# A change to a kernel

A Trainium2 kernel in Tile. Each change is traced through the code before it is run; then its result is given, and at the end why.

## The inputs

From the reference program:

~~~python
D_MODEL = 1024
BATCH = 1
SEQ = 1024
DEPTH = 1
DEC_BATCH = 1
DEC_SEQ = 64
PAST_LEN = 256
CHUNK = 64
D_MIX = D_MODEL
ATTN_WIDTH = D_MIX // 2
HEAD_DIM = 64
N_HEADS = ATTN_WIDTH // HEAD_DIM
N_KV_HEADS = 2
Q_PER_KV = N_HEADS // N_KV_HEADS
WINDOW = 128
WIN_CHUNKS = WINDOW // CHUNK
SSM_WIDTH = D_MIX - ATTN_WIDTH
SSM_GROUP = 16
SSM_GROUPS = SSM_WIDTH // SSM_GROUP
SSM_STATE = 64
D_FF = -(-8 * D_MODEL // (3 * 256)) * 256
PROJ_Q = N_HEADS * HEAD_DIM
PROJ_KV = N_KV_HEADS * HEAD_DIM
D_IN_PROJ = PROJ_Q + 2 * PROJ_KV + SSM_WIDTH
DN_ALPHA = (2.0 * DEPTH) ** 0.25
DN_BETA = (8.0 * DEPTH) ** -0.25
LN_EPS = 1e-5
NEG_INF = -1e30
kernel_name = "hymba_swa_sink_s5_deepnorm_stream_step"
~~~

The reference program's inputs, by name, type and shape:

~~~text
x_prompt: float32 [1, 1024, 1024]
x_sample: float32 [1, 64, 1024]
cache_win_k: float32 [1, 1, 128, 2, 64]
cache_win_v: float32 [1, 1, 128, 2, 64]
state_ssm_re: float32 [1, 1, 32, 64]
state_ssm_im: float32 [1, 1, 32, 64]
ln_in_g: float32 [1024]
ln_in_b: float32 [1024]
w_in: float32 [1, 1024, 1280]
attn_sinks: float32 [1, 8]
ssm_lambda_re: float32 [1, 32, 64]
ssm_lambda_im: float32 [1, 32, 64]
ssm_log_step: float32 [1, 32]
ssm_b_re: float32 [1, 32, 64, 16]
ssm_b_im: float32 [1, 32, 64, 16]
ssm_c_re: float32 [1, 32, 16, 64]
ssm_c_im: float32 [1, 32, 16, 64]
ssm_d: float32 [1, 512]
w_glu: float32 [1, 512, 512]
b_glu: float32 [1, 512]
w_out: float32 [1, 1024, 1024]
ln1_g: float32 [1, 1024]
ln1_b: float32 [1, 1024]
w_gate_up: float32 [1, 1024, 5632]
w_down: float32 [1, 2816, 1024]
ln2_g: float32 [1, 1024]
ln2_b: float32 [1, 1024]
~~~

## The kernel

This version passes the check below. Parts that the changes do not touch are left out, as marked.

~~~python
import math
from contextlib import ExitStack
import concourse.bass as bass
import concourse.tile as tile
from concourse import mybir
from concourse._compat import with_exitstack
from concourse.masks import make_identity
F32 = mybir.dt.float32
F32R = mybir.dt.float32r
BF16 = mybir.dt.bfloat16
I32 = mybir.dt.int32
AF = mybir.ActivationFunctionType
ALU = mybir.AluOpType
PSUM = bass.MemoryType.PSUM
DRAM = bass.MemoryType.DRAM
T = 1088
NS = 64
KT = 136
D = 1024
NKT = 8
DFF_T = 22
ALPHA = 2.0 ** 0.25
EPS = 1e-5
NEG = -1.0e30
# ... lines 25 to 92 stand in the diff
        k0, k1 = LN_TILES[i]
# ... lines 94 to 100 stand in the diff
        V.tensor_scalar(st[0:n, 14:15], st[0:n, 13:14], EPS, None, op0=ALU.add)
        P_.tensor_tensor(st[0:n, 15:16], st[0:n, 14:15], nhalf[0:n, 0:1], op=ALU.pow)
        V.tensor_scalar(st[0:n, 16:17], st[0:n, 12:13], st[0:n, 15:16], -1.0, op0=ALU.mult, op1=ALU.mult)
        S_.activation(x[0:n, 0:D], x[0:n, 0:D], AF.Identity, bias=st[0:n, 16:17], scale=st[0:n, 15:16])
        P_.tensor_tensor(x[0:n, 0:D], x[0:n, 0:D], gb[0:n, 0:D], op=ALU.mult)
        V.tensor_tensor(x[0:n, 0:D], x[0:n, 0:D], bb[0:n, 0:D], op=ALU.add)
        for hf in range(2):
            pt = PB(f"lnp{i}_{hf}")
            for j in range(4):
                PE.transpose(pt[:, j * n:(j + 1) * n], x[0:n, (4 * hf + j) * 128:(4 * hf + j + 1) * 128], ident[0:n, 0:n])
            src = pt[:, 0:4 * n].rearrange("p (j s k) -> p j s k", j=4, s=8)
            h = xh[hf].rearrange("p j (s k) -> p j s k", s=8)[:, :, :, k0:k1]
# ... lines 113 to 120 stand in the diff
        eng.tensor_tensor(t1, a_i, b_i, op=ALU.mult)
        eng.tensor_tensor(o_r, t0, t1, op=ALU.subtract)
        eng.tensor_tensor(t0, a_r, b_i, op=ALU.mult)
        eng.tensor_tensor(t1, a_i, b_r, op=ALU.mult)
        eng.tensor_tensor(o_i, t0, t1, op=ALU.add)
    def powers(eng, pr, pi, ncol, tmp):
        for s, n in ((1, 1), (2, 2), (4, 4)):
            ar = pr[:, :, s:s + 1].to_broadcast([128, ncol, n])
            ai = pi[:, :, s:s + 1].to_broadcast([128, ncol, n])
            t0 = tmp[:, 0:ncol * n].rearrange("p (a b) -> p a b", b=n)
            t1 = tmp[:, 256:256 + ncol * n].rearrange("p (a b) -> p a b", b=n)
            cmul(eng, pr[:, :, s + 1:s + 1 + n], pi[:, :, s + 1:s + 1 + n], ar, ai,
                 pr[:, :, 1:1 + n], pi[:, :, 1:1 + n], t0, t1)
    PR = {}
    def ssm_params():
        pt = R(F32, "prm")
# ... lines 137 to 141 left out
        for n in ("lr", "li", "ls"):
            SP.dma_start(c(n), I["ssm_" + n])
        B12 = R(F32, "B12")
        C12 = R(F32, "C12")
        SP.dma_start(B12[:, 0:1024], I["ssm_b12"])
# ... lines 147 to 168 left out
        V.tensor_scalar(n_, n_, 12582912.0, None, op0=ALU.subtract)
# ... lines 170 to 172 left out
        for cc in (C1, C2, C3):
# ... lines 174 to 196 left out
        V.tensor_tensor(den, lr, lr, op=ALU.mult)
# ... lines 198 to 217 left out
        V.tensor_tensor(bb1, b1_, frb, op=ALU.mult)
        V.tensor_tensor(t3, b2_, f2b, op=ALU.mult)
        V.tensor_tensor(bb1, bb1, t3, op=ALU.add)
        V.tensor_tensor(bb2, b2_, frb, op=ALU.mult)
        V.tensor_tensor(t3, b1_, f2b, op=ALU.mult)
        V.tensor_tensor(bb2, bb2, t3, op=ALU.subtract)
# ... lines 224 to 228 left out
        PR.update(pwr=pwr, pwi=pwi, pw2=pw2, bb1=bb1, bb2=bb2, c1=c1, c2=c2)
    SH8 = [128, 8, 8, 16]
    def ssm_we(q):
        gs = slice(8 * q, 8 * q + 8)
# ... lines 233 to 236 left out
        P_.tensor_tensor(w4, PR["pwr"][:, gs, 0:8, None].to_broadcast(SH8), PR["bb1"][:, gs, None, :].to_broadcast(SH8), op=ALU.mult)
        P_.tensor_tensor(t4, PR["pw2"][:, gs, 0:8, None].to_broadcast(SH8), PR["bb2"][:, gs, None, :].to_broadcast(SH8), op=ALU.mult)
        P_.tensor_tensor(we, we, tm, op=ALU.add)
        WET[q] = R(F32, f"WET{q}", 1024)
        for hf in range(2):
            p = PB(f"wep{q}_{hf}")
            for j in range(4):
                g = 4 * hf + j
                PE.transpose(p[:, j * 128:(j + 1) * 128], we[:, g * 128:(g + 1) * 128], ident)
            S_.activation(WET[q][:, hf * 512:(hf + 1) * 512], p, AF.Copy)
    def ssm_k(q):
        if q == 0:
            dt_ = R(F32, "dtl")
            SP.dma_start(dt_[0:16, 512:544], I["ssm_d"])
            PR["dtl"] = dt_[0:16, 0:512].rearrange("p (g c) -> p g c", c=16)
            V.tensor_tensor(PR["dtl"], dt_[0:16, 512:544, None].to_broadcast([16, 32, 16]),
                            ident[0:16, None, 0:16].to_broadcast([16, 32, 16]), op=ALU.mult)
        g0 = 8 * q
        gs = slice(g0, g0 + 8)
        bb1, c1, c2 = PR["bb1"], PR["c1"], PR["c2"]
        ca = R(F32, f"ca{q}", 1024)
        tm = R(F32, f"cat{q}", 1024)
        w4 = ca.rearrange("p (g r c) -> p g r c", g=8, r=8)
        t4 = tm.rearrange("p (g r c) -> p g r c", g=8, r=8)
# ... lines 261 to 267 stand in the diff
            p = PB(f"kp{q}_{hf}")
            for j in range(4):
                g = g0 + 4 * hf + j
                gl = 4 * hf + j
                PE.matmul(p[0:16, j * 128:j * 128 + 16], bb1[:, g, :], c1[:, g, :], start=True, stop=True)
# ... lines 273 to 291 stand in the diff
        S_.activation(h[:, 0:n], w[:, 0:n], AF.Copy)
        V.tensor_tensor(l[:, 0:n], w[:, 0:n], f32(h[:, 0:n]), op=ALU.subtract)
# ... lines 294 to 304 stand in the diff
    def wl_in(m, where="w"):
        return wload(I["w_in"][m].rearrange("p a b -> p (a b)"), f"win{m}", 1024, where)
    def inproj(m, evac, w=None, cs=(0, 1, 2)):
# ... lines 308 to 314 stand in the diff
    def u_proj(q, w=None):
        u = R(F32, f"u{q}")
        inproj(6 + q, lambda c, p: S_.activation(chunk(u, c), p, AF.Copy), w)
# ... lines 318 to 324 stand in the diff
        for r in range(8):
            SP.dma_start(u3[16 * r:16 * r + 16], uscr[q].rearrange("(g c) s k -> s c g k", c=16)[7 - r])
        SP.dma_start(urc[q], u3)
        for jj in range(4):
            p = PB(f"e{q}_{jj}")
            for g2_ in range(2):
                g = 2 * jj + g2_
                PE.matmul(p[:, g2_ * KT:(g2_ + 1) * KT], WET[q][:, g * 128:(g + 1) * 128], u3[:, g, :], start=True, stop=True)
            j = 4 * q + jj
            for ri in range(2):
                for g2_ in range(2):
                    cpy(S_ if ri == g2_ else V, st[64 * g2_:64 * g2_ + 64, ri, j, :], p[64 * ri:64 * ri + 64, g2_ * KT:(g2_ + 1) * KT])
    def ssm_scan():
        st = SX["S"].rearrange("p i j (b m) -> p i j b m", m=8)
        tt = R(F32, "sct")
# ... lines 340 to 342 left out
        ar = A8R[:, None, :, 1:2].to_broadcast(sh)
        ai = A8I[:, None, :, 1:2].to_broadcast(sh)
        for m in range(1, 8):
            V.tensor_tensor(t1, st[:, :, :, :, m - 1], ar, op=ALU.mult)
            V.tensor_tensor(t2, st[:, :, :, :, m - 1], ai, op=ALU.mult)
            V.tensor_tensor(st[:, :, :, :, m], st[:, :, :, :, m], t1, op=ALU.add)
            V.tensor_tensor(st[:, 0, :, :, m], st[:, 0, :, :, m], t2[:, 1], op=ALU.subtract)
            V.tensor_tensor(st[:, 1, :, :, m], st[:, 1, :, :, m], t2[:, 0], op=ALU.add)
        cc = R(F32, "carry")
        C = cc[:, 0:576].rearrange("p (i j b) -> p i j b", i=2, j=16)
        v1 = cc[:, 576:608].rearrange("p (i j) -> p i j", i=2)
        v2 = cc[:, 608:640].rearrange("p (i j) -> p i j", i=2)
        fin = cc[:, 640:704].rearrange("p (x i j) -> p x i j", x=2, i=2)
        h0 = cc[:, 704:736].rearrange("p (i j) -> p i j", i=2)
        SP.dma_start(h0, I["ssm_h0"])
        V.tensor_copy(C[:, :, :, 0], h0)
        V.memset(C[:, :, :, 1], 0.0)
        a64r = A8R[:, None, :, 8].to_broadcast([128, 2, 16])
        a64i = A8I[:, None, :, 8].to_broadcast([128, 2, 16])
        for b in range(17):
            o = fin[:, 0] if b == 0 else C[:, :, :, b + 1]
            V.tensor_tensor(v1, C[:, :, :, b], a64r, op=ALU.mult)
            V.tensor_tensor(v2, C[:, :, :, b], a64i, op=ALU.mult)
            V.tensor_tensor(v1, v1, st[:, :, :, b, 7], op=ALU.add)
# ... lines 367 to 378 stand in the diff
        tz = set_[:, 3, 0:1024].rearrange("p (g x) -> p g x", g=8)
        SP.dma_start(u3, urc[q])
        SP.dma_start(ca, cascr[q])
        SP.dma_start(tz, tscr[:, 8 * q:8 * q + 8, :])
        qt = R(F32, f"qt{q}")
        qu = set_[:, 1]
# ... lines 385 to 387 left out
        js = slice(4 * q, 4 * q + 4)
        pr = A8R[:, js, None, 0:8].to_broadcast(sh)
        pi = A8I[:, js, None, 0:8].to_broadcast(sh)
        cr = C[:, 0, js, 0:17, None].to_broadcast(sh)
        ci = C[:, 1, js, 0:17, None].to_broadcast(sh)
        V.tensor_tensor(Q[:, 0], pr, cr, op=ALU.mult)
        V.tensor_tensor(W[:, 0], pi, ci, op=ALU.mult)
        V.tensor_tensor(Q[:, 1], pr, ci, op=ALU.mult)
# ... lines 396 to 398 left out
        for ri in range(2):
            V.tensor_tensor(Q[:, ri, :, :, 1:8], Q[:, ri, :, :, 1:8], st[:, ri, js, :, 0:7], op=ALU.add)
        qk = qt.rearrange("p (i j k) -> p i j k", i=2, j=4)
        for ri in range(2):
            for g2_ in range(2):
                cpy(S_ if ri == g2_ else P_, hx[64 * ri:64 * ri + 64, :, g2_, :], qk[64 * g2_:64 * g2_ + 64, ri])
        y = R(F32, f"Y{q}")
        y3 = y.rearrange("p (g k) -> p g k", g=8)
        for jj in range(4):
            p = PB(f"y{q}_{jj}")
            for g2_ in range(2):
                g = 2 * jj + g2_
                o = p[:, g2_ * KT:(g2_ + 1) * KT]
                PE.matmul(o, tz[:, g, :], u3[:, g, :], start=True, stop=False)
                PE.matmul(o, ca[:, g, :], hx[:, jj, g2_, :], start=False, stop=True)
            S_.activation(y[:, 2 * jj * KT:2 * (jj + 1) * KT], p[:, 0:2 * KT], AF.Gelu)
        for s in range(8):
            SP.dma_start(yscr[q].rearrange("(g c) s k -> s c g k", c=16)[s], y3[16 * s:16 * s + 16])
    AT = {}
    def k_proj():
        kr = R(F32, "krow")
        AT["k"] = kr
        AT["KH"] = [R(F32R, f"KH{g}") for g in range(2)]
        AT["KL"] = [R(F32R, f"KL{g}") for g in range(2)]
        def ev(c, p):
            k0, k1 = CH[c]
            S_.activation(kr.rearrange("p (k s) -> p s k", s=8)[:, :, k0:k1], p, AF.Copy)
# ... lines 426 to 433 stand in the diff
        for g in range(2):
            a, b = slice(64 * g, 64 * g + 64), slice(64 - 64 * g, 128 - 64 * g)
            S_.activation(kh[g][a, t], src[a], AF.Copy)
            V.tensor_copy(kh[g][b, t], src[a])
            V.tensor_tensor(kl[g][a, t], src[a], f32(kh[g][a, t]), op=ALU.subtract)
            V.tensor_copy(kl[g][b, t], f32(kl[g][a, t]))
    def cache_kv():
# ... lines 441 to 448 stand in the diff
        k_split(ck[:, 0:128], slice(0, 128), AT["CH"], AT["CL"])
        AT["CV"] = ckr[:, 512:768].rearrange("p (g x) -> p g x", g=2)
        v_split(AT["CV"], ck[:, 128:256].rearrange("p (g d) -> p g d", g=2), 128)
        AT["SV"] = ckr[:, 768:1024].rearrange("p (g x) -> p g x", g=2)
    def v_split(dst, src, n):
        S_.activation(dst[0:n, :, 0:64], src, AF.Copy)
        V.tensor_tensor(dst[0:n, :, 64:128], src, f32(dst[0:n, :, 0:64]), op=ALU.subtract)
# ... lines 456 to 463 stand in the diff
        PE.transpose(p[0:64, 0:128], vr[:, 0:64], ident)
        v_split(AT["SV"], p[0:64, 0:128].rearrange("p (g d) -> p g d", g=2), 64)
        for i in range(8):
            p = PB(f"vp{i}")
            PE.transpose(p[:, 0:128], vr[:, 64 + 128 * i:192 + 128 * i], ident)
            v_split(AT["V"][i], p[:, 0:128].rearrange("p (g d) -> p g d", g=2), 128)
    def q_proj(i, w, c_):
        if c_ == 0:
            AT["Q", i], AT["Q", i + 4] = R(F32R, f"Q{i}"), R(F32R, f"Q{i + 4}")
        q0, q1 = AT["Q", i], AT["Q", i + 4]
        def ev(c, p):
            k0, k1 = CH[c]
            for h, qq in ((0, q0), (1, q1)):
                a, b = slice(64 * h, 64 * h + 64), slice(64 - 64 * h, 128 - 64 * h)
                v3 = qq.rearrange("p (k s) -> p s k", s=8)[:, :, k0:k1]
                S_.activation(v3[a], p[a], AF.Copy)
                V.tensor_tensor(v3[b], p[a], f32(v3[a]), op=ALU.subtract)
        inproj(i, ev, w, (c_,))
    mix = {}
    UN = {}
# ... lines 484 to 487 left out
    def at_score(j, g):
        t0, nk = at_base(j)
        if (j, g) == (-1, 0):
# ... lines 491 to 497 stand in the diff
            p = PB(f"s{j}_{g}_{hb}")
            for hh in range(2):
                q = AT["Q", 4 * g + 2 * hb + hh][:, t0:t0 + 128]
                o = p[:, 256 * hh:256 * hh + nk]
                if j < 0:
                    PE.matmul(o[:, 0:128], q, AT["CH"][g], start=True, stop=False)
                    PE.matmul(o[:, 0:128], q, AT["CL"][g], start=False, stop=True)
                    PE.matmul(o[:, 128:192], q, AT["KH"][g][:, 0:64], start=True, stop=False)
                    PE.matmul(o[:, 128:192], q, AT["KL"][g][:, 0:64], start=False, stop=True)
                else:
                    ks = slice(t0 + 128 - nk, t0 + 128)
                    PE.matmul(o, q, AT["KH"][g][:, ks], start=(hh == 0), stop=False, skip_group_check=True)
                    PE.matmul(o, q, AT["KL"][g][:, ks], start=False, stop=False, skip_group_check=True)
            p3 = p.rearrange("p (h k) -> p h k", h=2)
            if j == 0:
                PE.matmul(p3[:, :, 64:128], mind, mrhs[:, :, 1, :], start=False, stop=True, skip_group_check=True)
            elif j > 0:
                PE.matmul(p.rearrange("p (h e k) -> p h e k", h=2, e=4)[:, :, 0:4:3, :], mind, mrhs, start=False, stop=True, skip_group_check=True)
            V.reduce_max(sm[:, 2 * hb:2 * hb + 2], p3[:, :, 0:nk], axis=mybir.AxisListType.X)
            sps.append(p3)
        gs = slice(4 * g, 4 * g + 4)
        negm, es, den = sm[:, 4:8], sm[:, 8:12], sm[:, 12:16]
        V.scalar_tensor_tensor(negm, sm[:, 0:4], -0.125, snk[:, 1, gs], op0=ALU.mult, op1=ALU.min)
        V.tensor_tensor(es, snk[:, 0, gs], negm, op=ALU.add)
        for h in range(4):
            S_.activation(pr[:, 256 * h:256 * h + nk], sps[h // 2][:, h % 2, 0:nk], AF.Exp, bias=negm[:, h:h + 1],
                          scale=0.125, accum_out=sm[:, 16 + h:17 + h])
        S_.activation(es, es, AF.Exp)
        V.tensor_tensor(den, sm[:, 16:20], es, op=ALU.add)
        V.reciprocal(den, den)
        for h in range(4):
            ph = pr[:, 256 * h:256 * h + nk]
            P_.tensor_scalar(ph, ph, den[:, h:h + 1], 0.0, op0=ALU.mult, op1=ALU.add)
# ... lines 531 to 534 left out
    def at_trans(j, g):
        u = UN[j, g]
        u["px"] = []
        for ki, (k0, kn, v) in enumerate(at_keys(j)):
            pt = PB(f"pt{j}_{g}_{ki}")
            for h in range(4):
                PE.transpose(pt[0:kn, 128 * h:128 * h + 128], u["P"][:, 256 * h + k0:256 * h + k0 + kn], ident)
            px = X(F32R, f"px{j}_{g}_{ki}")
            ph, pl = px[0:kn, 0:512], px[0:kn, 512:1024]
            S_.activation(ph, pt[0:kn, :], AF.Copy)
            V.tensor_tensor(pl, pt[0:kn, :], f32(ph), op=ALU.subtract)
            u["px"].append((ph, pl))
    def at_pv(j, g):
        t0, _ = at_base(j)
        kts = at_keys(j)
        op = PB(f"o{j}_{g}")
        for ki, (k0, kn, v) in enumerate(kts):
            ph, pl = UN[j, g]["px"][ki]
# ... lines 553 to 559 stand in the diff
        V.tensor_tensor(sg_, op[0:64, :], sg_, op=ALU.add)
        if g == 1:
            nk_ = 8 if j < 0 else 16
            k0 = t0 // 8
            src = so.rearrange("p (i k s) -> p i s k", i=4, s=8)[:, :, :, 0:nk_]
            h = mix["Ah"].rearrange("p i (s k) -> p i s k", s=8)[:, :, :, k0:k0 + nk_]
            l = mix["Al"].rearrange("p i (s k) -> p i s k", s=8)[:, :, :, k0:k0 + nk_]
            S_.activation(h, src, AF.Copy)
            V.tensor_tensor(l, src, f32(h), op=ALU.subtract)
    YF = {}
    def y_load(q):
        y, h, l = R(F32, f"yf{q}"), R(F32R, f"yh{q}"), R(F32R, f"yl{q}")
        SP.dma_start(y.rearrange("p (s k) -> p s k", s=8), yscr[q])
        S_.activation(h, y, AF.Copy)
        V.tensor_tensor(l, y, f32(h), op=ALU.subtract)
        YF[q] = (y, h, l)
    def glu(m):
        if m == 0:
            mix["Sh"], mix["Sl"] = R4(F32R, "mSh"), R4(F32R, "mSl")
# ... lines 579 to 587 stand in the diff
            h, l = chunk(mix["Sh"][:, m], c), chunk(mix["Sl"][:, m], c)
            S_.activation(h, s3, AF.Copy)
            V.tensor_tensor(l, s3, f32(h), op=ALU.subtract)
    Fr = {}
# ... lines 592 to 598 stand in the diff
            Fr[k] = fb[:, k] if k < 4 else R(F32, f"f{k}")
            SP.dma_start(Fr[k], xscr[k])
    def oproj(m, half, cs):
        h_, l_ = mix["Ah" if half == 0 else "Sh"], mix["Al" if half == 0 else "Sl"]
# ... lines 603 to 609 stand in the diff
            if half == 0:
                V.scalar_tensor_tensor(f, f, ALPHA, p3, op0=ALU.mult, op1=ALU.add)
            else:
                V.tensor_tensor(f, f, p3, op=ALU.add)
    H = {}
    def fm_norm(gi, c, gg, bbias, out):
# ... lines 616 to 618 left out
        nt = R4(F32, f"nt{gi}{c}")
        ta, tb = nt[:, 0], nt[:, 1]
        A = [nt[:, i, 0:n].rearrange("p (s k) -> p s k", s=8) for i in range(4)]
        f = [chunk(Fr[k], c) for k in range(8)]
        for i in range(4):
            (V if i % 2 == 0 else P_).tensor_tensor(A[i], f[2 * i], f[2 * i + 1], op=ALU.add)
        V.tensor_tensor(A[0], A[0], A[1], op=ALU.add)
        P_.tensor_tensor(A[2], A[2], A[3], op=ALU.add)
        V.tensor_tensor(A[0], A[0], A[2], op=ALU.add)
        mu = PB(f"mu{c}")
        PE.matmul(mu[:, 0:n], omean, ta[:, 0:n], start=True, stop=True)
# ... lines 630 to 632 left out
        for i in range(4):
            sq = nt[:, i, 512:512 + n].rearrange("p (s k) -> p s k", s=8)
            S_.activation(A[i], f[2 * i], AF.Square)
            S_.activation(sq, f[2 * i + 1], AF.Square)
            (V if i % 2 == 0 else P_).tensor_tensor(A[i], A[i], sq, op=ALU.add)
        V.tensor_tensor(A[0], A[0], A[1], op=ALU.add)
        P_.tensor_tensor(A[2], A[2], A[3], op=ALU.add)
        V.tensor_tensor(A[0], A[0], A[2], op=ALU.add)
        nj = -(-n // 128)
        va = PB(f"va{c}")
# ... lines 643 to 649 stand in the diff
            w = min(128, n - 128 * j)
            V.tensor_scalar(rs[0:w, j:j + 1], va[0:w, j:j + 1], EPS, None, op0=ALU.add)
            P_.tensor_tensor(rs[0:w, 4 + j:5 + j], rs[0:w, j:j + 1], nhalf[0:w, 0:1], op=ALU.pow)
            V.tensor_scalar(dg[0:w, 128 * j:128 * j + w], ident[0:w, 0:w], rs[0:w, 4 + j:5 + j], None, op0=ALU.mult)
            PE.matmul(rp[:, 128 * j:128 * j + w], ones[0:w, :], dg[0:w, 128 * j:128 * j + w], start=True, stop=True)
        rstd = rp[:, 0:n].rearrange("p (s k) -> p s k", s=8)
        for k in range(8):
            V.scalar_tensor_tensor(f[k], f[k], gg[:, k:k + 1], rstd, op0=ALU.mult, op1=ALU.mult)
            (P_ if k % 2 else V).tensor_scalar(f[k], f[k], bbias[:, k:k + 1], None, op0=ALU.add)
            out(c, k, f[k])
    def ln1_out(c, k, f):
        if (k, "h") not in H:
            if k == 0:
                hb = R4(F32R, "hb")
                H["b"] = [hb[:, i] for i in range(4)]
            H[k, "h"], H[k, "l"] = (H["b"][2 * k], H["b"][2 * k + 1]) if k < 2 else (R(F32R, f"hh{k}"), R(F32R, f"hl{k}"))
        h, l = chunk(H[k, "h"], c), chunk(H[k, "l"], c)
        S_.activation(h, f, AF.Copy)
        V.tensor_tensor(l, f, f32(h), op=ALU.subtract)
    def ln2_out(c, k, f):
        k0, k1 = CH[c]
        SP.dma_start(O["y"].rearrange("a p (s k) -> a p s k", s=8)[k, :, :, k0:k1], f)
    ACT_ = {}
    def gu_load(m):
        if m % 2 == 0:
            ACT_["t"] = R4(F32R, f"act{m // 2}")
        t_ = ACT_["t"]
        ACT_[m] = (t_[:, 2 * (m % 2)], t_[:, 2 * (m % 2) + 1])
        ACT_["w", m] = [wload(I["w_gu"][2 * m + i].rearrange("p a b -> p (a b)"), f"wgu{m}_{i}", 1024, X if i else "w") for i in range(2)]
    def gu_mm(m, c):
        ws = ACT_["w", m]
        ah, al = ACT_[m]
# ... lines 682 to 691 stand in the diff
        h, l = chunk(ah, c), chunk(al, c)
        S_.activation(h, s3, AF.Copy)
        V.tensor_tensor(l, s3, f32(h), op=ALU.subtract)
    def gate_up(m):
        gu_load(m)
        for c in range(3):
            gu_mm(m, c)
    def dn_load(m0, nb, mo, where="w"):
        return wload(I["w_dn"][mo, :, m0:m0 + nb, :], f"wd{m0}_{mo}", nb * 128, where)
    def down(m0, nb, first, mo, w, cs=(0, 1, 2)):
# ... lines 702 to 708 stand in the diff
            if first:
                V.scalar_tensor_tensor(f, f, ALPHA, p3, op0=ALU.mult, op1=ALU.add)
            else:
                V.tensor_tensor(f, f, p3, op=ALU.add)
# ... lines 713 to 779 left out
    m0 = 0
    blocks = []
    for nb in FF_BLOCKS:
        blocks.append((m0, nb))
        m0 += nb
    done = 2
    for bi, (m0, nb) in enumerate(blocks):
        ahead = m0 + nb + (1 if bi + 1 < len(blocks) else 0)
        while done < ahead:
            gate_up(done)
            done += 1
        if bi + 1 < len(blocks):
            for mo in range(8):
                down(m0, nb, bi == 0, mo, dn_load(m0, nb, mo))
        else:
            RW = lambda dt, name: R(dt, name, 1024)
            wd = [dn_load(m0, nb, mo, "w" if mo < 2 else (X if mo < 4 else RW)) for mo in range(8)]
            order = (1, 2, 0)
            for i, c in enumerate(order):
                for mo in range(8):
                    down(m0, nb, False, mo, wd[mo], (c,))
# ... lines 801 to 806 stand in the diff
}
def _prepare(inp):
    import numpy as np
    import ml_dtypes
    a = {}
    x = np.concatenate([inp["x_sample"][0], inp["x_prompt"][0]], 0).reshape(KT, 8, D)
    a["xt"] = np.concatenate([x[k0:k1].transpose(1, 0, 2).reshape(-1, D) for k0, k1 in LN_TILES], 0)
    a["ln_in_g"] = inp["ln_in_g"].reshape(1, D)
    a["ln_in_b"] = inp["ln_in_b"].reshape(1, D)
    w = inp["w_in"][0]
    heads = [w[:, 64 * h:64 * h + 64] for h in range(8)]
    cols = [np.concatenate([heads[i], heads[i + 4]], 1) for i in range(4)]
    cols += [w[:, 512:640], w[:, 640:768]] + [w[:, 768 + 128 * i:896 + 128 * i] for i in range(4)]
    a["w_in"] = np.stack([c.reshape(8, 128, 128).transpose(1, 0, 2) for c in cols])
    a["w_glu"] = inp["w_glu"][0].reshape(4, 128, 4, 128).transpose(2, 1, 0, 3)
    wo = inp["w_out"][0]
    rows = np.concatenate([np.concatenate([wo[64 * i:64 * i + 64], wo[64 * (i + 4):64 * (i + 4) + 64]], 0) for i in range(4)] + [wo[512:]], 0)
# ... lines 824 to 827 left out
    a["b_glu"] = inp["b_glu"][0].reshape(4, 128).T
    for n in ("ln1_g", "ln1_b", "ln2_g", "ln2_b"):
        v = inp[n]
        a[n] = v.reshape(8, 128).T
    a["sinks"] = np.broadcast_to(inp["attn_sinks"][0].reshape(1, 8), (128, 8))
    ck = inp["cache_win_k"][0, 0].reshape(128, 128)
# ... lines 834 to 857 left out
def _finish(r):
# ... lines 859 to 861 left out
    wks = win(np.ascontiguousarray(r["wks"].T))
    wvs = win(np.concatenate([r["wvs_c"], r["wvs_n"].T], 0))
    st = r["ssm"].reshape(2, 64, 2, 2, 16).transpose(2, 3, 4, 0, 1).reshape(2, 2, 1, 1, 32, 64)
# ... lines 865 to 867 left out
def kernel(**inputs):
# ... lines 869 to 875 left out
    I = {k[3:]: nc.dram_tensor(k, v.shape, _mybir.dt.from_np(v.dtype), kind="ExternalInput").ap() for k, v in arrays.items()}
    O = {k: nc.dram_tensor(f"out_{k}", s, F32, kind="ExternalOutput").ap() for k, s in _OUTS.items()}
# ... lines 878 to 881 left out
~~~

## The check

Each version is built for the chip and then run in the instruction-level simulator with its race detector on. The run must end, and the outputs must be finite and agree with the reference within bounds. A version can fail by a data race, a semaphore race, a deadlock, NaN or inf, wrong values, a read of memory that it has not written, or a refusal by the build. The simulator fills memory that was never written with NaN and refuses most reads of bytes that still belong to an earlier tile. Tile gives a tile its slot at its first write; tiles of one tag take their slots in the order in which the code first writes them, while other ready work may be reordered; a deadlock over slots is found when the kernel is built.

## Change 1, to the kernel above

~~~diff
--- before.py
+++ after.py
@@ -25,68 +25,328 @@
 CH = [(0, 40), (40, 88), (88, 136)]
 LN_TILES = [(0, 16), (16, 32), (32, 40), (40, 56), (56, 72), (72, 88), (88, 104), (104, 120), (120, 136)]
 FF_BLOCKS = [4, 4, 4, 4, 6]
+class _Queue:
+    def __init__(self, plan, eng, real):
+        self.plan, self.eng, self.real = plan, eng, real
+    def __getattr__(self, name):
+        real = getattr(self.real, name)
+        return lambda *a, **k: self.plan.record(self.eng, name, real, a, k)
+class _Op:
+    __slots__ = ("eng", "calls", "cost", "lag", "deps", "first", "tiles", "table", "idx", "nuse", "start", "end", "prio")
+class Plan:
+    CROSS, SAME = 150.0, 60.0
+    def __init__(self, nc):
+        self.nc = nc
+        self.ops = []
+        self.info = {}
+        self.bufs = {}
+        self.cur = None
+        self.cache = {}
+        self.base = 0.0
+        self.V, self.S, self.P, self.PE, self.SP = (
+            _Queue(self, e, r) for e, r in (("V", nc.vector), ("S", nc.scalar), ("P", nc.gpsimd), ("PE", nc.tensor), ("SP", nc.sync)))
+    def own(self, t, tag, bufs):
+        import numpy as np
+        ap = t[:]
+        words = int(ap.ap[0][0])
+        psum = ap.space == PSUM
+        size = 1 if psum else (8 * words if tag else 128 * words)
+        self.info[ap.tensor.name] = {"tag": tag, "words": words, "psum": psum, "w": np.full(size, -1, np.int32), "rd": [], "ops": set()}
+        if tag:
+            self.bufs[tag] = bufs
+        return t
+    def region(self, ap):
+        import numpy as np
+        i = self.info.get(ap.tensor.name)
+        if i is None:
+            return None, None
+        if i["psum"]:
+            return i, np.zeros(1, np.int64)
+        key = (ap.tensor.name, ap.offset, tuple(ap.ap))
+        got = self.cache.get(key)
+        if got is None:
+            dims = [(int(s), int(n)) for s, n in ap.ap]
+            if i["tag"]:
+                p0, off = divmod(int(ap.offset), i["words"])
+                n = dims[0][1]
+                free = np.zeros(1, np.int64) + off
+                for s, c in dims[1:]:
+                    if s:
+                        free = (free[:, None] + s * np.arange(c)[None]).ravel()
+                blocks = np.arange(p0 // 16, (p0 + n - 1) // 16 + 1)
+                got = (blocks[:, None] * i["words"] + free[None]).ravel()
+            else:
+                got = np.zeros(1, np.int64) + int(ap.offset)
+                for s, c in dims:
+                    if s:
+                        got = (got[:, None] + s * np.arange(c)[None]).ravel()
+            self.cache[key] = got
+        return i, got
+    def group(self):
+        from contextlib import contextmanager
+        @contextmanager
+        def g():
+            self.cur = "open"
+            yield
+            self.cur = None
+        return g()
+    def record(self, eng, name, real, a, k):
+        aps = [x for x in list(a) + list(k.values()) if isinstance(x, bass.AP)]
+        outs = [aps[0]] + [k[n] for n in ("accum_out",) if n in k]
+        ins = [x for x in aps[1:] if not any(x is o for o in outs)]
+        if isinstance(self.cur, _Op):
+            op = self.cur
+        else:
+            op = _Op()
+            op.eng, op.calls, op.cost, op.lag, op.deps, op.first, op.tiles, op.table = eng, [], 0.0, 0.0, set(), [], set(), None
+            op.idx = len(self.ops)
+            op.prio = op.idx + self.base
+            self.ops.append(op)
+            if self.cur == "open":
+                self.cur = op
+        assert op.eng == eng
+        op.calls.append((real, a, k))
+        cost, lag = self.price(eng, name, outs[0], ins, a, k)
+        op.cost += cost
+        op.lag = max(op.lag, lag)
+        if eng == "S" and name == "activation":
+            f = a[2] if len(a) > 2 else k["func"]
+            if f in (AF.Exp, AF.Sin, AF.Gelu, AF.Sigmoid, AF.Silu):
+                op.table = f
+        for ap in ins:
+            i, r = self.region(ap)
+            if i is not None:
+                op.deps.update(int(x) for x in set(i["w"][r].tolist()))
+                self.touch(op, i, ap)
+                i["rd"].append((op.idx, r))
+        for ap in outs:
+            i, r = self.region(ap)
+            if i is not None:
+                op.deps.update(int(x) for x in set(i["w"][r].tolist()))
+                if i["rd"]:
+                    import numpy as np
+                    m = np.zeros(len(i["w"]), bool)
+                    m[r] = True
+                    op.deps.update(x for x, rr in i["rd"] if m[rr].any())
+                i["w"][r] = op.idx
+                self.touch(op, i, ap)
+        op.deps.discard(-1)
+        op.deps.discard(op.idx)
+    def touch(self, op, i, ap):
+        if not i["tag"]:
+            return
+        n = ap.tensor.name
+        if not i["ops"]:
+            op.first.append(n)
+        i["ops"].add(op.idx)
+        op.tiles.add(n)
+    def price(self, eng, name, out, ins, a, k):
+        n = 1
+        for s, c in out.ap[1:]:
+            n *= int(c)
+        nin = n
+        for x in ins[:1]:
+            nin = 1
+            for s, c in x.ap[1:]:
+                nin *= int(c)
+        m = max(n, nin)
+        if name == "dma_start":
+            nb = m * int(out.ap[0][1]) * 4
+            return 460.0, 1700.0 + nb / 330.0
+        if eng == "PE":
+            if name == "transpose":
+                return 2 * max(n, 64) / 2.4 + 3, 0.0
+            dt = ins[0].dtype
+            return ((4 * max(n, 64) / 2.4 + 5) if dt == F32 else max(n, 256 if dt == F32R else 64) / 2.4 + 3.4), 0.0
+        ps_ = any(self.info.get(x.tensor.name, {}).get("psum") for x in ins)
+        if eng == "S":
+            p = sum(isinstance(k.get(x), bass.AP) for x in ("bias", "scale", "accum_out"))
+            return 55.0 + 93.0 * p + 0.833 * m, 0.0
+        if eng == "V":
+            if name == "reciprocal":
+                return 60.0 + 6.2 * m, 0.0
+            if name in ("tensor_copy", "tensor_scalar") and not ps_:
+                return 70.0 + 0.52 * m, 0.0
+            return (126.0 if name == "scalar_tensor_tensor" else 66.0) + 1.05 * m, 0.0
+        if name == "tensor_tensor":
+            return 100.0 + (165.0 if k.get("op") == ALU.pow else 2.2) * m, 0.0
+        return 100.0 + (1.4 if name == "tensor_scalar" else 3.4) * m, 0.0
+    def order(self):
+        import heapq
+        ops = self.ops
+        n = len(ops)
+        succ = [[] for _ in range(n)]
+        left = [0] * n
+        for o in ops:
+            left[o.idx] = len(o.deps)
+            for d in o.deps:
+                succ[d].append(o.idx)
+        fifo, head = {}, {}
+        for o in ops:
+            for t in o.first:
+                fifo.setdefault(self.info[t]["tag"], []).append(t)
+        pos = {}
+        for tag, l in fifo.items():
+            head[tag] = 0
+            for j, t in enumerate(l):
+                pos[t] = j
+        slots = {tag: [0.0] * self.bufs[tag] for tag in fifo}
+        rest = {t: len(i["ops"]) for t, i in self.info.items() if i["tag"]}
+        lastend = {}
+        free = {e: 0.0 for e in ("PE", "V", "S", "P", "SP")}
+        ready = {e: [] for e in free}
+        dma_free, lanes, table = 0.0, [], None
+        rt = [0.0] * n
+        for o in ops:
+            if not left[o.idx]:
+                heapq.heappush(ready[o.eng], (o.prio, o.idx))
+        done, seq = 0, []
+        now = 0.0
+        while done < n:
+            best = None
+            for e, q in ready.items():
+                cand = None
+                for pr, x in sorted(q):
+                    o = ops[x]
+                    st = max(free[e], rt[x])
+                    ok = True
+                    need = {}
+                    for t in o.first:
+                        tag = self.info[t]["tag"]
+                        if pos[t] != head[tag] + need.get(tag, 0) or len(slots[tag]) <= need.get(tag, 0):
+                            ok = False
+                            break
+                        st = max(st, sorted(slots[tag])[need.get(tag, 0)])
+                        need[tag] = need.get(tag, 0) + 1
+                    if not ok:
+                        continue
+                    if o.eng == "SP" and len(lanes) >= 8:
+                        st = max(st, lanes[-8])
+                    if cand is None or st < cand[0] - 1e-6:
+                        cand = (st, pr, x)
+                    if st <= free[e]:
+                        break
+                if cand and (best is None or cand < best):
+                    best = cand
+            if best is None:
+                raise RuntimeError("no instruction can go on: " + ", ".join(f"{e}:{[ops[x].idx for _, x in sorted(q)[:3]]}" for e, q in ready.items()))
+            st, _, x = best
+            o = ops[x]
+            ready[o.eng].remove((o.prio, x))
+            heapq.heapify(ready[o.eng])
+            for t in o.first:
+                tag = self.info[t]["tag"]
+                head[tag] += 1
+                slots[tag].remove(min(slots[tag]))
+            cost = o.cost
+            if o.table is not None and o.table != table:
+                cost += 1283.0
+                table = o.table
+            o.start = st
+            free[o.eng] = st + cost
+            o.end = st + cost
+            if o.eng == "SP":
+                b = max(st + 1100.0, dma_free)
+                dma_free = b + o.lag - 1700.0
+                o.end = dma_free + 900.0
+                lanes.append(o.end)
+                lanes.sort()
+            for t in o.tiles:
+                rest[t] -= 1
+                lastend[t] = max(lastend.get(t, 0.0), o.end)
+                if not rest[t]:
+                    slots[self.info[t]["tag"]].append(lastend[t] + self.CROSS)
+            for y in succ[x]:
+                p = ops[y]
+                lat = 0.0 if p.eng == o.eng == "PE" else (self.SAME if p.eng == o.eng else self.CROSS)
+                rt[y] = max(rt[y], o.end + lat)
+                left[y] -= 1
+                if not left[y]:
+                    heapq.heappush(ready[p.eng], (p.prio, y))
+            seq.append(x)
+            done += 1
+        self.seq = seq
+        return max(o.end for o in ops)
+    def issue(self):
+        for x in self.seq:
+            for real, a, k in self.ops[x].calls:
+                real(*a, **k)
 @with_exitstack
 def layer(ctx: ExitStack, tc: tile.TileContext, I, O):
     nc = tc.nc
-    V, S_, P_, PE, SP = nc.vector, nc.scalar, nc.gpsimd, nc.tensor, nc.sync
+    plan = Plan(nc)
+    V, S_, P_, PE, SP = plan.V, plan.S, plan.P, plan.PE, plan.SP
+    own = plan.own
     cst = ctx.enter_context(tc.tile_pool(name="cst", bufs=1))
     big = ctx.enter_context(tc.tile_pool(name="big", bufs=5))
     row = ctx.enter_context(tc.tile_pool(name="row", bufs=17))
     wp = ctx.enter_context(tc.tile_pool(name="wp", bufs=2))
     tp = ctx.enter_context(tc.tile_pool(name="tp", bufs=2))
-    ps = ctx.enter_context(tc.tile_pool(name="ps", bufs=8, space=PSUM))
+    psm = ctx.enter_context(tc.tile_pool(name="psm", bufs=3, space=PSUM))
+    psx = ctx.enter_context(tc.tile_pool(name="psx", bufs=5, space=PSUM))
     dr = ctx.enter_context(tc.tile_pool(name="dr", bufs=1, space=DRAM))
     def R(dt, name, words=1088):
-        return row.tile([128, words], dt, tag="R", name=name)
+        return own(row.tile([128, words], dt, tag="R", name=name), "R", 17)
     def R4(dt, name):
-        return big.tile([128, 4, T], dt, tag="R4", name=name)
+        return own(big.tile([128, 4, T], dt, tag="R4", name=name), "R4", 5)
     def X(dt, name):
-        return wp.tile([128, 1024], dt, tag="X", name=name, bufs=4)
+        return own(wp.tile([128, 1024], dt, tag="X", name=name, bufs=4), "X", 4)
     def PB(name):
-        return ps.tile([128, 512], F32, tag="ps", name=name)
+        return own(psx.tile([128, 512], F32, tag="px", name=name), "px", 5)
+    def PM(name):
+        return own(psm.tile([128, 512], F32, tag="pm", name=name), "pm", 3)
+    def TP(shape, tag, name, bufs):
+        return own(tp.tile(shape, F32, tag=tag, name=name, bufs=bufs), tag, bufs)
+    def C_(shape, dt, name):
+        return own(cst.tile(shape, dt, name=name), "cst_" + name, 1)
+    def DT(shape, name):
+        return own(dr.tile(shape, F32, name=name), None, 0)
     def f32(ap):
         return ap.bitcast(F32)
     def cpy(eng, out, in_):
         if eng is S_:
             S_.activation(out, in_, AF.Copy)
+        elif eng is P_:
+            P_.tensor_scalar(out, in_, 1.0, 0.0, op0=ALU.mult, op1=ALU.add)
         else:
             eng.tensor_copy(out, in_)
     ident = cst.tile([128, 128], F32, name="ident")
     make_identity(nc, ident)
-    ones = cst.tile([128, 128], F32, name="ones")
+    own(ident, "cst_ident", 1)
+    ones = C_([128, 128], F32, "ones")
     P_.memset(ones, 1.0)
-    omean = cst.tile([128, 128], F32, name="omean")
+    omean = C_([128, 128], F32, "omean")
     P_.memset(omean, 1.0 / D)
-    nhalf = cst.tile([128, 4], F32, name="nhalf")
+    nhalf = C_([128, 4], F32, "nhalf")
     V.memset(nhalf, -0.5)
-    sgn = cst.tile([128, 1], F32, name="sgn")
+    sgn = C_([128, 1], F32, "sgn")
     V.memset(sgn[0:64], 1.0)
     V.memset(sgn[64:128], -1.0)
-    mind = cst.tile([2, 128], BF16, name="mind")
-    mrhs = cst.tile([2, 2, 2, 64], BF16, name="mrhs")
+    mind = C_([2, 128], BF16, "mind")
+    mrhs = C_([2, 2, 2, 64], BF16, "mrhs")
     SP.dma_start(mind, I["mask_ind"])
     SP.dma_start(mrhs, I["mask_rhs"])
-    vec = cst.tile([128, 4 + 4 * NKT], F32, name="vec")
+    vec = C_([128, 4 + 4 * NKT], F32, "vec")
     SP.dma_start(vec[:, 0:4], I["b_glu"])
     for i, n in enumerate(["ln1_g", "ln1_b", "ln2_g", "ln2_b"]):
         SP.dma_start(vec[:, 4 + 8 * i:12 + 8 * i], I[n])
     bglu = vec[:, 0:4]
     g1, b1, g2, b2 = (vec[:, 4 + 8 * i:12 + 8 * i] for i in range(4))
-    snk = cst.tile([128, 2, 8], F32, name="snk")
+    snk = C_([128, 2, 8], F32, "snk")
     SP.dma_start(snk[:, 0], I["sinks"])
     V.tensor_scalar(snk[:, 1], snk[:, 0], -1.0, None, op0=ALU.mult)
-    uscr = [dr.tile([128, 8, KT], F32, name=f"uscr{q}") for q in range(4)]
-    urc = [dr.tile([128, 8, KT], F32, name=f"urc{q}") for q in range(4)]
-    yscr = [dr.tile([128, 8, KT], F32, name=f"yscr{q}") for q in range(4)]
-    xscr = [dr.tile([128, T], F32, name=f"xscr{q}") for q in range(NKT)]
-    kscr = dr.tile([16, 32, 128], F32, name="kscr")
-    cascr = [dr.tile([128, 8, 128], F32, name=f"cascr{q}") for q in range(4)]
-    tscr = dr.tile([128, 32, 128], F32, name="tscr")
+    uscr = [DT([128, 8, KT], f"uscr{q}") for q in range(4)]
+    urc = [DT([128, 8, KT], f"urc{q}") for q in range(4)]
+    yscr = [DT([128, 8, KT], f"yscr{q}") for q in range(4)]
+    xscr = [DT([128, T], f"xscr{q}") for q in range(NKT)]
+    kscr = DT([16, 32, 128], "kscr")
+    cascr = [DT([128, 8, 128], f"cascr{q}") for q in range(4)]
+    tscr = DT([128, 32, 128], "tscr")
     gb = R(F32, "gb")
     bb = R(F32, "bb")
     for t_, n in ((gb, "ln_in_g"), (bb, "ln_in_b")):
         a = I[n]
-        P_.dma_start(t_[:, 0:D], bass.AP(tensor=a.tensor, offset=a.offset, ap=[[0, 128], [1, D]]))
+        SP.dma_start(t_[:, 0:D], bass.AP(tensor=a.tensor, offset=a.offset, ap=[[0, 128], [1, D]]))
     xh = [R4(F32R, f"xh{i}") for i in range(2)]
     xl = [R4(F32R, f"xl{i}") for i in range(2)]
     def ln_in(i):
@@ -94,7 +354,7 @@
         n = 8 * (k1 - k0)
         x = R(F32, f"x{i}")
         SP.dma_start(x[0:n, 0:D], I["xt"][8 * k0:8 * k1, :])
-        st = tp.tile([128, 24], F32, tag="lnst", name=f"st{i}", bufs=3)
+        st = TP([128, 24], "lnst", f"st{i}", 3)
         for j in range(2):
             V.bn_stats(st[0:n, 6 * j:6 * j + 6], x[0:n, 512 * j:512 * j + 512])
         V.bn_aggr(st[0:n, 12:14], st[0:n, 0:12].rearrange("p (a b) -> p a b", a=2))
@@ -113,8 +373,8 @@
             l = xl[hf].rearrange("p j (s k) -> p j s k", s=8)[:, :, :, k0:k1]
             S_.activation(h, src, AF.Copy)
             V.tensor_tensor(l, src, f32(h), op=ALU.subtract)
-    A8R = cst.tile([128, 16, 9], F32, name="A8R")
-    A8I = cst.tile([128, 16, 9], F32, name="A8I")
+    A8R = C_([128, 16, 9], F32, "A8R")
+    A8I = C_([128, 16, 9], F32, "A8I")
     WET = [None] * 4
     def cmul(eng, o_r, o_i, a_r, a_i, b_r, b_i, t0, t1):
         eng.tensor_tensor(t0, a_r, b_r, op=ALU.mult)
@@ -261,7 +521,7 @@
         V.tensor_tensor(w4, PR["pwr"][:, gs, 1:9, None].to_broadcast(SH8), c1[:, gs, None, :].to_broadcast(SH8), op=ALU.mult)
         P_.tensor_tensor(t4, PR["pwi"][:, gs, 1:9, None].to_broadcast(SH8), c2[:, gs, None, :].to_broadcast(SH8), op=ALU.mult)
         V.tensor_tensor(ca, ca, tm, op=ALU.subtract)
-        P_.dma_start(cascr[q], ca.rearrange("p (g x) -> p g x", g=8))
+        SP.dma_start(cascr[q], ca.rearrange("p (g x) -> p g x", g=8))
         ko = R(F32, f"ko{q}")
         k3 = ko[0:16, 0:1024].rearrange("p (g x) -> p g x", g=8)
         for hf in range(2):
@@ -273,19 +533,19 @@
                 PE.matmul(p[0:16, j * 128 + 16:j * 128 + 128], bb1[:, g, :], ca[:, gl * 128:gl * 128 + 112], start=True, stop=True)
             S_.activation(k3[:, 4 * hf:4 * hf + 4, :], p[0:16, :].rearrange("p (j x) -> p j x", j=4), AF.Copy)
         V.tensor_tensor(k3[:, :, 0:16], k3[:, :, 0:16], PR["dtl"][:, gs, :], op=ALU.add)
-        P_.dma_start(kscr[:, gs, :], k3)
+        SP.dma_start(kscr[:, gs, :], k3)
     def ssm_t():
         zt = R(F32, "zt")
         P_.memset(zt[:, 0:128], 0.0)
-        P_.dma_start(tscr, zt[:, None, 0:128].to_broadcast([128, 32, 128]))
+        SP.dma_start(tscr, zt[:, None, 0:128].to_broadcast([128, 32, 128]))
         for r in range(8):
             sft = 16 * (7 - r)
-            P_.dma_start(tscr[16 * r:16 * r + 16, :, sft:128], kscr[:, :, 0:128 - sft])
+            SP.dma_start(tscr[16 * r:16 * r + 16, :, sft:128], kscr[:, :, 0:128 - sft])
     def wload(src, name, n=1024, where="w"):
-        w = wp.tile([128, 1024], F32, tag="ws", name=name + "s")
+        w = own(wp.tile([128, 1024], F32, tag="ws", name=name + "s"), "ws", 2)
         if where == "w":
-            h = wp.tile([128, 1024], F32R, tag="wh", name=name + "h")
-            l = wp.tile([128, 1024], F32R, tag="wl", name=name + "l")
+            h = own(wp.tile([128, 1024], F32R, tag="wh", name=name + "h"), "wh", 2)
+            l = own(wp.tile([128, 1024], F32R, tag="wl", name=name + "l"), "wl", 2)
         else:
             h, l = where(F32R, name + "h"), where(F32R, name + "l")
         SP.dma_start(w[:, 0:n] if len(src.shape) == 2 else w[:, 0:n].rearrange("p (a b) -> p a b", b=src.shape[2]), src)
@@ -294,11 +554,12 @@
         return h, l
     def mm3(out, wh, wl, moves, w0=0):
         n = len(moves)
-        for i, (mh, ml) in enumerate(moves):
-            c_ = slice(w0 + 128 * i, w0 + 128 * i + 128)
-            PE.matmul(out, wh[:, c_], mh, start=(i == 0), stop=False)
-            PE.matmul(out, wh[:, c_], ml, start=False, stop=False)
-            PE.matmul(out, wl[:, c_], mh, start=False, stop=(i == n - 1))
+        with plan.group():
+            for i, (mh, ml) in enumerate(moves):
+                c_ = slice(w0 + 128 * i, w0 + 128 * i + 128)
+                PE.matmul(out, wh[:, c_], mh, start=(i == 0), stop=False)
+                PE.matmul(out, wh[:, c_], ml, start=False, stop=False)
+                PE.matmul(out, wl[:, c_], mh, start=False, stop=(i == n - 1))
     def chunk(ap, c):
         k0, k1 = CH[c]
         return ap.rearrange("p (s k) -> p s k", s=8)[:, :, k0:k1]
@@ -308,7 +569,7 @@
         wh, wl = w or wl_in(m)
         for c in cs:
             n = 8 * (CH[c][1] - CH[c][0])
-            p = PB(f"ip{m}_{c}")
+            p = PM(f"ip{m}_{c}")
             mm3(p[:, 0:n], wh, wl, [(chunk(xh[k // 4][:, k % 4], c), chunk(xl[k // 4][:, k % 4], c)) for k in range(8)])
             evac(c, p[:, 0:n].rearrange("p (s k) -> p s k", s=8))
     SX = {}
@@ -318,7 +579,7 @@
         SP.dma_start(uscr[q], u.rearrange("p (s k) -> p s k", s=8))
     def ssm_in(q):
         if q == 0:
-            SX["S"] = big.tile([128, 2, 16, KT], F32, tag="R4", name="S")
+            SX["S"] = own(big.tile([128, 2, 16, KT], F32, tag="R4", name="S"), "R4", 5)
         st = SX["S"]
         u = R(F32, f"U{q}")
         u3 = u.rearrange("p (g k) -> p g k", g=8)
@@ -367,12 +628,12 @@
             V.tensor_tensor(o[:, 0], v1[:, 0], v2[:, 1], op=ALU.subtract)
             V.tensor_tensor(o[:, 1], v1[:, 1], v2[:, 0], op=ALU.add)
         V.tensor_copy(fin[:, 1], C[:, :, :, 17])
-        P_.dma_start(O["ssm"], cc[:, 640:704])
+        SP.dma_start(O["ssm"], cc[:, 640:704])
         SX["C"] = C
     def ssm_out(q):
         C = SX["C"]
         st = SX["S"].rearrange("p i j (b m) -> p i j b m", m=8)
-        set_ = big.tile([128, 4, T], F32, tag="R4", name=f"sset{q}")
+        set_ = R4(F32, f"sset{q}")
         u3 = set_[:, 0].rearrange("p (g k) -> p g k", g=8)
         hx = set_[:, 1].rearrange("p (j g k) -> p j g k", j=4, g=2)
         ca = set_[:, 2, 0:1024].rearrange("p (g x) -> p g x", g=8)
@@ -426,8 +687,8 @@
             t = slice(8 * k0, 8 * k1)
             k_split(kr[:, t], t)
         inproj(4, ev)
-        P_.dma_start(O["wkp"], kr[:, T - 128:T])
-        P_.dma_start(O["wks"][:, 64:128], kr[:, 0:64])
+        SP.dma_start(O["wkp"], kr[:, T - 128:T])
+        SP.dma_start(O["wks"][:, 64:128], kr[:, 0:64])
     def k_split(src, t, kh=None, kl=None):
         kh = kh or AT["KH"]
         kl = kl or AT["KL"]
@@ -441,8 +702,8 @@
         ck = R(F32, "ck")
         SP.dma_start(ck[:, 0:128], I["cache_kt"])
         SP.dma_start(ck[:, 128:256], I["cache_v"])
-        P_.dma_start(O["wks"][:, 0:64], ck[:, 64:128])
-        P_.dma_start(O["wvs_c"], ck[64:128, 128:256])
+        SP.dma_start(O["wks"][:, 0:64], ck[:, 64:128])
+        SP.dma_start(O["wvs_c"], ck[64:128, 128:256])
         ckr = R(F32R, "ckr")
         AT["CH"] = [ckr[:, 128 * g:128 * g + 128] for g in range(2)]
         AT["CL"] = [ckr[:, 256 + 128 * g:384 + 128 * g] for g in range(2)]
@@ -456,8 +717,8 @@
     def v_proj():
         vr = R(F32, "vrow")
         inproj(5, lambda c, p: S_.activation(vr.rearrange("p (k s) -> p s k", s=8)[:, :, CH[c][0]:CH[c][1]], p, AF.Copy))
-        P_.dma_start(O["wvp"], vr[:, T - 128:T])
-        P_.dma_start(O["wvs_n"], vr[:, 0:64])
+        SP.dma_start(O["wvp"], vr[:, T - 128:T])
+        SP.dma_start(O["wvs_n"], vr[:, 0:64])
         vt = [R(F32R, f"V{i}", 1024) for i in range(2)]
         AT["V"] = [vt[i // 4][:, 256 * (i % 4):256 * (i % 4) + 256].rearrange("p (g x) -> p g x", g=2) for i in range(8)]
         p = PB("vps")
@@ -491,7 +752,7 @@
             mix["Ah"], mix["Al"] = R4(F32R, "mAh"), R4(F32R, "mAl")
             AT["P"] = R4(F32, "P")
         pr = AT["P"][:, (2 * j + 2 + g) % 4, 0:1024]
-        sm = tp.tile([128, 24], F32, tag="sm", name=f"sm{j}_{g}", bufs=3)
+        sm = TP([128, 24], "sm", f"sm{j}_{g}", 3)
         UN[j, g] = {"P": pr}
         sps = []
         for hb in range(2):
@@ -553,7 +814,7 @@
             PE.matmul(op, v[0:kn, g, :], ph, start=(ki == 0), stop=False)
             PE.matmul(op, v[0:kn, g, :], pl, start=False, stop=(ki == len(kts) - 1))
         if g == 0:
-            UN["so"] = tp.tile([128, 512], F32, tag="so", name=f"so{j}", bufs=1)
+            UN["so"] = TP([128, 512], "so", f"so{j}", 1)
         so = UN["so"]
         sg_ = so[64 * g:64 * g + 64, :]
         S_.activation(sg_, op[64:128, :], AF.Copy)
@@ -579,9 +840,9 @@
         wh, wl = wload(I["w_glu"][m].rearrange("p a b -> p (a b)"), f"wglu{m}", 512)
         for c in range(3):
             n = 8 * (CH[c][1] - CH[c][0])
-            p = PB(f"gl{m}_{c}")
+            p = PM(f"gl{m}_{c}")
             mm3(p[:, 0:n], wh, wl, [(chunk(YF[k][1], c), chunk(YF[k][2], c)) for k in range(4)])
-            sg = tp.tile([128, 384], F32, tag="ta", name=f"sg{m}_{c}")
+            sg = TP([128, 384], "ta", f"sg{m}_{c}", 2)
             S_.activation(sg[:, 0:n], p[:, 0:n], AF.Sigmoid, bias=bglu[:, m:m + 1])
             s3 = sg[:, 0:n].rearrange("p (s k) -> p s k", s=8)
             V.tensor_tensor(s3, s3, chunk(YF[m][0], c), op=ALU.mult)
@@ -592,7 +853,7 @@
     def x0_spill(k):
         t_ = R(F32, f"x0_{k}")
         P_.tensor_tensor(t_, f32(xh[k // 4][:, k % 4]), f32(xl[k // 4][:, k % 4]), op=ALU.add)
-        P_.dma_start(xscr[k], t_)
+        SP.dma_start(xscr[k], t_)
     def x0_load():
         fb = R4(F32, "fb")
         for k in range(8):
@@ -603,7 +864,7 @@
         wh, wl = wload(I["w_out"][half, m].rearrange("p a b -> p (a b)"), f"wo{half}_{m}_{cs[0]}", 512)
         for c in cs:
             n = 8 * (CH[c][1] - CH[c][0])
-            p = PB(f"op{half}_{m}_{c}")
+            p = PM(f"op{half}_{m}_{c}")
             mm3(p[:, 0:n], wh, wl, [(chunk(h_[:, k], c), chunk(l_[:, k], c)) for k in range(4)])
             p3 = p[:, 0:n].rearrange("p (s k) -> p s k", s=8)
             f = chunk(Fr[m], c)
@@ -643,7 +904,7 @@
         for j in range(nj):
             w = min(128, n - 128 * j)
             PE.matmul(va[0:w, j:j + 1], ta[:, 128 * j:128 * j + w], omean[:, 0:1], start=True, stop=True)
-        rs = tp.tile([128, 8], F32, tag="rs", name=f"rs{c}")
+        rs = TP([128, 8], "rs", f"rs{gi}{c}", 2)
         dg = tb[:, 0:128 * nj]
         rp = PB(f"rp{c}")
         for j in range(nj):
@@ -682,10 +943,10 @@
         n = 8 * (CH[c][1] - CH[c][0])
         pp = []
         for i in range(2):
-            p = PB(f"gu{m}_{c}_{i}")
+            p = PM(f"gu{m}_{c}_{i}")
             mm3(p[:, 0:n], ws[i][0], ws[i][1], [(chunk(H[k, "h"], c), chunk(H[k, "l"], c)) for k in range(8)])
             pp.append(p)
-        sg = tp.tile([128, 384], F32, tag="ta", name=f"si{m}_{c}")
+        sg = TP([128, 384], "ta", f"si{m}_{c}", 2)
         S_.activation(sg[:, 0:n], pp[0][:, 0:n], AF.Silu)
         V.tensor_tensor(sg[:, 0:n], sg[:, 0:n], pp[1][:, 0:n], op=ALU.mult)
         s3 = sg[:, 0:n].rearrange("p (s k) -> p s k", s=8)
@@ -702,7 +963,7 @@
         wh, wl = w
         for c in cs:
             n = 8 * (CH[c][1] - CH[c][0])
-            p = PB(f"dn{m0}_{mo}_{c}")
+            p = PM(f"dn{m0}_{mo}_{c}")
             mm3(p[:, 0:n], wh, wl, [(chunk(ACT_[m0 + i][0], c), chunk(ACT_[m0 + i][1], c)) for i in range(nb)])
             p3 = p[:, 0:n].rearrange("p (s k) -> p s k", s=8)
             f = chunk(Fr[mo], c)
@@ -801,6 +1062,8 @@
                 if i:
                     fm_norm(1, order[i - 1], g2, b2, ln2_out)
             fm_norm(1, order[2], g2, b2, ln2_out)
+    plan.order(); plan.seq=list(range(len(plan.ops)))
+    plan.issue()
 _OUTS = {
     "y": (8, 128, T), "wkp": (128, 128), "wvp": (128, 128), "wks": (128, 128),
     "wvs_c": (64, 128), "wvs_n": (128, 64), "ssm": (128, 64),
~~~

### Trace

1. The diff, hunk by hunk.
   - `Plan`, `_Queue` and `_Op` are added. Engine calls are recorded with their APs, `order()` computes a modelled order and `issue()` replays calls.
   - In `layer`, the five engine names become recording queues. PSUM pool `ps` (8) becomes `psm` (3, tag `pm`) and `psx` (5, tag `px`). Constants, rows and DRAM tiles pass through `own`.
   - `cpy` on `P_` becomes `tensor_scalar` with 1.0 and 0.0.
   - DMAs move from `P_` to `SP`: gb/bb, cascr, kscr, tscr, O["ssm"], wkp, wks, wvs, wvp and xscr.
   - `mm3` is wrapped in `plan.group()`.
   - `inproj`, `glu`, `oproj`, `gu_mm` and `down` take banks from `PM`.
   - `rs{c}` becomes `rs{gi}{c}`. The other small tiles go through `TP` with the same shapes and counts (lnst 3, sm 3, so 1, ta 2, rs 2).
   - At the end: `plan.order(); plan.seq=list(range(len(plan.ops)))`, then `plan.issue()`.

2. What order is issued? `order()` sets `self.seq`, but the next statement replaces it with 0, 1, 2, ..., n-1. `op.idx = len(self.ops)` numbers ops by recording. Op 0 is the `ones` memset, since `make_identity(nc, ident)` emits directly before it. A middle op is replayed as recorded. The last is the final `ln2_out` DMA. So the replay is the old program order, and the computed order never reaches the builder.

3. Can grouping reorder calls? Within `mm3`, `self.cur = "open"` becomes the first `_Op`, and later calls append to it. With n=8 moves there are 24 matmuls in one op, start on the first and stop on the last. No other engine is called inside the `with`, so `assert op.eng == eng` holds, and `self.cur = None` ends it. The order inside is unchanged.

4. Do recorded arguments stay valid until replay? APs are built eagerly: `p[:, 0:n]`, `chunk(...)`, slices with concrete c and k. The lambdas in `inproj` evacuations run during recording. `UN["so"]` is rebound, but each AP was already taken. The tuple `a` and dict `k` are fresh per call. `issue()` runs inside `layer`, before `ctx` closes the pools.

5. All `tile()` calls now precede all instructions. Could seventeen `R` slots be exhausted by names alone? The slot is given at first write, and first writes come in replay order, which is the old one. The R, R4, X, ws, wh and wl sequences are therefore as before.

6. `order()` still runs and can raise. Missing dependencies inside it would not matter after the override, but a stall or an index error would. Take the lowest-numbered unfinished op x: its deps all have smaller numbers, so they are done. Its first-touched tile follows only tiles of the same tag touched earlier, so `pos[t] != head[tag]` is false for it. Its slot is free if the tiles ahead have finished. For `pm`, `gu_mm` holds two banks of 3 until the multiply, and the others hold one. For `px`, `at_score` holds two, `at_trans` up to one per key tile within its loop, `at_pv` one, `fm_norm` at most mu, va and rp, and the others one. All are within 5, and each bank's last access lies in the function that took it. Later first touches cannot jump the FIFO. No stall follows for these tags.

7. Does `fifo` break on repeated names? `fm_norm` takes `PB(f"mu{c}")`, `va{c}` and `rp{c}` for gi=0 and again for gi=1. If `ap.tensor.name` were just the given string, `pos["mu0"]` would hold the later position. The first one would then never match `head`, giving the RuntimeError. The passing code already created two tiles with each of these names (and `rs{c}`) as distinct tensors. Whether the builder adds a suffix to the tensor name is not shown. Only `rs` was renamed. This stays a residual risk, not a demonstrated fault.

8. Do the maps index in bounds? For a tagged tile, `words` is the row step and `size` is 8*words. Partition 127 gives block 7, so the highest index is 7*words + words-1. `tscr` has words 4096 and size 128*4096, and its highest element is 524287. `kscr` has 16 rows, well inside. The permuted `uscr` APs go through the offset-plus-steps branch, highest 128*1088-1. `f32` keeps 4-byte elements. A PSUM map has one cell. `mind` uses BF16 counts consistently.

9. Is `aps[0]` present when a whole tile is passed, as in `P_.memset(ones, 1.0)`? The kernel calls `.rearrange`, `.bitcast` and slicing directly on tiles and uses them as instruction operands, which fits tiles being APs. The class itself is not printed. `accum_out` is added to the outs, and per-partition scalars go to the ins. No printed caller uses a return value, so `record` returning None is harmless.

10. PSUM space: 3 + 5 = 8 banks of 2 KiB, and each tile is 512 fp32 = 2048 bytes. That is exactly the 8 banks per partition. Two live tiles never share a bank, so the split adds no collision. A next tile in a bank waits for the accesses of the old one.

11. Deadlock from the smaller pools at replay? `gu_mm(m, 0)` takes banks 0 and 1; `gu_mm(m, 1)` takes bank 2, then waits for one of 0 or 1. These are freed by `S_.activation(sg...)` and the V multiply, neither of which needs another `pm` bank. They need a `ta` slot of 2, freed by the earlier chunk's h and l. The last `down` chunk holds one `pm` while `fm_norm` takes `px`; the tags are separate. No cycle.

12. DMAs moved to SP. Casts are for GpSimd only according to the Trainium skill's DMA page; sources and destinations here are all F32, with no accumulate. gb is a source broadcast `[[0,128],[1,D]]`, which is legal. The tscr fill has 128*32 = 4096 runs of 512 B, far below 65,535 per engine. The kscr-to-tscr copies have at most 16*32 = 512 runs each.

13. Order among these DMAs: the zero fill writes `tscr`, then eight copies write `sft:128` over it, then `ssm_out` reads it. Sharing a queue does not order them, as the skill's DMA page says. But these are Tile-managed DRAM tiles, so the write-after-write and read-after-write waits are generated whichever engine issues them. The same holds for `cascr` and for `xscr`, which `x0_load` reads after the spill.

14. `cpy` on `P_`: used for ri != g2_, from `qk[64*g2_...]` to `hx[64*ri...]`. Both are SBUF, so the PSUM ban does not apply. 1.0*x + 0.0 keeps each finite fp32 value. GpSimd `tensor_scalar` with mult/add is already used in `at_score`. The shifted 64-partition operands match those of the former copy. The PSUM evacuations in `ssm_in` use S_ or V only.

15. `ident` is written by direct instructions before the replay, so reads follow it. The other constants are written as recorded before their first reads. SBUF shapes and buffer counts are unchanged.

16. Weighing: the replay equals the old program order, the banks total 8, and the moved DMAs are legal and tracked. The riskiest new access is the deferred use of every tile after all `tile()` calls, closed by `plan.seq=list(range(len(plan.ops)))` with slots given at first write. The remaining doubt is `order()` raising over the repeated `mu`/`va`/`rp` names. Without evidence that the names collide, a pass is forecast.

Verdict before the run: it passes the check (chance of passing: 80 in 100).

### Result

The version passed the check.

## Why change 1 passed

A near version deadlocked:

~~~text
DeadlockException: Deadlock detected!
Tile wo0_2_0h_529 (needed by I-4024, InstActivation from kernel.py::273) is waiting for a slot of tag 'wh' of pool 'wp' (bufs=2); all of that tag's slots are held by wo0_0_0h_517, wo0_1_0h_523.
Tile wo0_4_0s_540 (needed by I-4026, InstDMACopy from kernel.py::273) is waiting for a slot of tag 'ws' of pool 'wp' (bufs=2); all of that tag's slots are held by wo0_2_0s_528, wo0_3_0s_534.
Tile sset2_448 (needed by I-2275, InstDMACopy from kernel.py::273) is waiting for a slot of tag 'R4' of pool 'big' (bufs=5); all of that tag's slots are held by S_191, sset0_366, sset1_407, xh1_120, xl1_122.
[cut]
~~~

From that version to this one:

~~~diff
--- before.py
+++ after.py
@@ -580,5 +580,5 @@
     def ssm_in(q):
         if q == 0:
-            SX["S"] = big.tile([128, 2, 16, KT], F32, tag="R4", name="S")
+            SX["S"] = own(big.tile([128, 2, 16, KT], F32, tag="R4", name="S"), "R4", 5)
         st = SX["S"]
         u = R(F32, f"U{q}")
@@ -634,5 +634,5 @@
         C = SX["C"]
         st = SX["S"].rearrange("p i j (b m) -> p i j b m", m=8)
-        set_ = big.tile([128, 4, T], F32, tag="R4", name=f"sset{q}")
+        set_ = R4(F32, f"sset{q}")
         u3 = set_[:, 0].rearrange("p (g k) -> p g k", g=8)
         hx = set_[:, 1].rearrange("p (j g k) -> p j g k", j=4, g=2)
@@ -1063,5 +1063,5 @@
                     fm_norm(1, order[i - 1], g2, b2, ln2_out)
             fm_norm(1, order[2], g2, b2, ln2_out)
-    plan.order()
+    plan.order(); plan.seq=list(range(len(plan.ops)))
     plan.issue()
 _OUTS = {
~~~

The version could most easily have broken in the new planner. `order()` computes an order that `issue()` would hand to the builder, and Tile gives slots at first write in the order written. Here `plan.seq=list(range(len(plan.ops)))` discards that order, so `issue()` replays recording order, in which the passing kernel's R4 first writes fit five slots.

The near version ran bare `plan.order()`, while `S` and `sset{q}` came straight from `big.tile`. For an unregistered tile, `region` returns `None, None`, so `record` adds no dependency and no entry in `op.first` for it. The planner therefore modelled neither the R4 slots those tiles take nor their data flow, and its order was issued.

The message fits: `sset2_448` waits for an R4 slot while `S_191`, `sset0_366`, `sset1_407`, `xh1_120` and `xl1_122` hold all five. Three of those holders were invisible to the planner. The `wh` and `ws` waits also named are likely downstream; the message is cut and does not show the full cycle.

This version registers both tiles through `own` and `R4`, and also overrides the order. Program order alone accounts for the issued slot sequence; registration lets `order()` count those tiles. Registration with the computed order issued is not run, so the two repairs are not separated.

On a chip. No chip run of this version is shown, and a pass in the simulator leaves that open.

The trace in hindsight. Step 2 decided it: the computed order never reaches the builder. Step 5 is false in "All `tile()` calls now precede all instructions": `make_identity(nc, ident)` emits directly before `ones` and every later tile is made, as step 2 itself says. Its conclusion stands, since slots go by first write. Step 6 tested only `pm` and `px`, leaving out R4, the tag at fault in the near version. The pass settles step 7: `order()` did not raise. Names such as `xh1_120` make a builder-added suffix the likely reason. Step 9 rested on a guess about the unprinted tile class, settled by the run.

To carry over. When a recording layer reorders instructions before Tile allocates slots, check that every tile sharing a counted tag is registered with it, and check whether the computed order or the recorded one is finally issued.
